# A change to a kernel

A Trainium2 kernel in Tile. Each change is traced through the code before it is run; then its result is given, and at the end why.

## The inputs

From the reference program:

~~~python
D_MODEL = 1024
BATCH = 1
SEQ = 512
DEPTH = 1
N_MEM = 256
D_FF = 2816
NORM_EPS = 1e-6
NEG_INF = -1e30
FORCE_SCORE = 1e4
NSA_HEADS = 8
NSA_GROUPS = 2
NSA_HPG = NSA_HEADS // NSA_GROUPS
NSA_HEAD_DIM = 64
CMP_BLOCK = 32
CMP_STRIDE = 16
CMP_HIDDEN = 256
SEL_BLOCK = 64
SEL_TOPK = 16
WINDOW = 512
WIN_QBLOCK = 128
SEL_QCHUNK = 16
REL_BUCKETS = 32
REL_MAX_DIST = 128
DN_HEADS = 4
DN_HEAD_DIM = 128
DN_CONV = 4
DN_CHUNK = 64
X_HEADS = 4
X_HEAD_DIM = 128
N_BRANCH = 3
NSA_Q = NSA_HEADS * NSA_HEAD_DIM
NSA_KV = NSA_GROUPS * NSA_HEAD_DIM
DN_W = DN_HEADS * DN_HEAD_DIM
X_W = X_HEADS * X_HEAD_DIM
IN_SPLITS = (NSA_Q, 6 * NSA_KV, 3 * NSA_HEADS, 3 * DN_W, DN_HEADS, DN_HEADS, DN_W, X_W)
IN_WIDTH = NSA_Q + 6 * NSA_KV + 3 * NSA_HEADS + 3 * DN_W + 2 * DN_HEADS + DN_W + X_W
kernel_name = "hybrid_nsa_deltanet_memory_macaron_block"
~~~

The reference program's inputs, by name, type and shape:

~~~text
x: float32 [1, 512, 1024]
mem: float32 [1, 256, 1024]
ffn1_pre_norm: float32 [1, 1024]
ffn1_w_gate: float32 [1, 1024, 2816]
ffn1_w_up: float32 [1, 1024, 2816]
ffn1_w_down: float32 [1, 2816, 1024]
ffn1_post_norm: float32 [1, 1024]
mix_pre_norm: float32 [1, 1024]
w_in: float32 [1, 1024, 3872]
cmp_pos_k: float32 [1, 32, 64]
cmp_pos_v: float32 [1, 32, 64]
cmp_k_w1: float32 [1, 2048, 256]
cmp_k_w2: float32 [1, 256, 64]
cmp_v_w1: float32 [1, 2048, 256]
cmp_v_w2: float32 [1, 256, 64]
rel_bias: float32 [32, 8]
dn_conv_w: float32 [1, 4, 1536]
dn_a_log: float32 [1, 4]
dn_dt_bias: float32 [1, 4]
dn_out_norm: float32 [1, 128]
mem_norm: float32 [1, 1024]
w_mem_kv: float32 [1, 1024, 1024]
w_branch_nsa: float32 [1, 512, 1024]
w_branch_dn: float32 [1, 512, 1024]
w_branch_mem: float32 [1, 512, 1024]
w_branch_gate: float32 [1, 1024, 3072]
w_out: float32 [1, 1024, 1024]
mix_post_norm: float32 [1, 1024]
ffn2_pre_norm: float32 [1, 1024]
ffn2_w_gate: float32 [1, 1024, 2816]
ffn2_w_up: float32 [1, 1024, 2816]
ffn2_w_down: float32 [1, 2816, 1024]
ffn2_post_norm: float32 [1, 1024]
~~~

## The kernel

This version passes the check below. Parts that the changes do not touch are left out, as marked.

~~~python
import contextlib
import math
import numpy as np
import concourse.bass as bass
import concourse.tile as tile
from concourse import mybir
from concourse._compat import with_exitstack
F32 = mybir.dt.float32
F32R = mybir.dt.float32r
BF16 = mybir.dt.bfloat16
I32 = mybir.dt.int32
AF = mybir.ActivationFunctionType
OP = mybir.AluOpType
AX = mybir.AxisListType
P = 128
D = 1024
KT = 8
TB = 4
SEQ = 512
NMEM = 256
DFF = 2816
FT = DFF // P
NH = 8
EPS = 1e-6
NEG = -1e30
RL, NJ = 640, 63
RC = RL + 16 * NJ
# ... lines 28 to 34 stand in the diff
        pool = lambda name, **k: ctx.enter_context(tc.tile_pool(name=name, **k))
        self.sp = pool("sp", bufs=2)
        self.cp = pool("cp", bufs=1)
        self.ring, self.ringi = None, 0
        self.nload, self.pool_every = 0, 0
        self.tp = pool("tp", bufs=2)
        self.wp = pool("wp", bufs=1)
        self.wx, self.nx = None, 0
        self.ps = pool("ps", bufs=1, space=bass.MemoryType.PSUM)
        self.dr = pool("dr", bufs=1, space=bass.MemoryType.DRAM)
        nc = self.nc
        wm = self.tp.tile([P, 512], BF16, tag="tmpb", bufs=2, name="wm")
# ... lines 47 to 50 left out
        pw = self.bank("o", "warm")
        for _ in range(PRM.get("warm", 10)):
            nc.tensor.matmul(pw, wm[:, :P], wm, start=True, stop=True)
        self.cst = self.cp.tile([P, C_END], F32, name="cst")
# ... lines 55 to 57 left out
        self.gpre = self.sp.tile([P, 4, KT], F32, name="gpre", bufs=1)
        self.msk = self.sp.tile([P, 9], F32, name="msk", bufs=1)
        nc.sync.dma_start(self.gpre, a["gains_pre"])
        self.x0 = x
# ... lines 62 to 64 left out
    BANKS = dict(mm=2, e=2, s=2, r=1, o=1)
    def mm(self, name="pmm"):
        return self.bank("mm", name)
    def bank4(self, i):
        return [self.bank(t, "acc_" + t) for t in (("mm", "mm", "o", "r"), ("e", "e", "s", "s"))[i]]
    def bank8(self):
        b = lambda t: self.bank(t, "acc_" + t)
        return [b("mm"), b("mm"), b("o"), b("r")], [b("e"), b("e"), b("s"), b("s")]
    WB, WX = (4, 3, 3), (2, 2, 1)
    def wload(self, src, n=512, lo=None):
        nc = self.nc
        wp, (r, h, l) = self.wp, self.WB
        self.nx += 1
        if self.wx is not None and self.nx % 3 == 0:
            wp, (r, h, l) = self.wx, self.WX
        ring = self.ring if self.ring and self.ringi >= 0 else (None, None)
        new = lambda i, tag, dt, bufs: wp.tile([P, n], dt, tag=tag, name=tag, bufs=bufs) if ring[i] is None else ring[i][:, self.ringi % KT]
        raw, hi = new(0, "wraw", F32, r), new(1, "whi", F32R, h)
        if lo is None:
            lo = wp.tile([P, n], F32R, tag="wlo", name="wlo", bufs=l)
        self.ringi += 1
        nc.sync.dma_start(raw, src)
        nc.scalar.copy(hi, raw)
        self.nload += 1
        eng = nc.gpsimd if self.pool_every and self.nload % self.pool_every == 0 else nc.vector
        eng.tensor_tensor(lo, raw, hi.bitcast(F32), op=OP.subtract)
        return hi, lo
    def wload2(self, src):
        return [self.wload(src[:, i * 512 : i * 512 + 512]) for i in range(2)]
    def mm3(self, out, lh, ll, rh, rl, first, last):
        t = self.nc.tensor
        t.matmul(out, lh, rh, start=first, stop=False)
        t.matmul(out, ll, rh, start=False, stop=False)
        t.matmul(out, lh, rl, start=False, stop=last)
    def split(self, hi, lo, src):
        self.nc.scalar.copy(hi, src)
        self.nc.vector.tensor_tensor(lo, src, hi.bitcast(F32), op=OP.subtract)
    def rsqrt(self, ss, n, scale, eps, name):
# ... lines 103 to 105 left out
        v.tensor_scalar(m, ss, float(scale), float(eps), op0=OP.mult, op1=OP.add)
# ... lines 107 to 116 left out
    def norm(self, xs, tbs, spread=False):
        nc = self.nc
        n = len(tbs)
        ss = self.sp.tile([P, n], F32, tag=f"ss{n}", name="ss")
# ... lines 121 to 130 left out
    def transp(self, xs, which, hi, lo, tbs, tags=("e",), ks=range(KT)):
# ... lines 132 to 142 left out
    def normT(self, xs, which, hi, lo, tbs, tags=("e",)):
        self.norm(xs, tbs)
        self.transp(xs, which, hi, lo, tbs, tags)
    def copy(self, eng, out, src):
        (self.nc.scalar.copy if eng == "s" else self.nc.vector.tensor_copy)(out, src)
# ... lines 148 to 152 left out
    def rowscale(self, xs, tbs, RB, engs, tag, after=None):
        nc = self.nc
        n = len(tbs)
        ss = self.sp.tile([P, n], F32, tag=f"ss{n}", name="ss")
# ... lines 157 to 170 left out
        nc.scalar.copy(RB[:, tbs[0] * P : tbs[0] * P + n * P], p)
    def sumsq(self, acc, s2, h, n):
        for i in range(n):
            jk = self.tp.tile([P, 512], BF16, tag="tmpa", bufs=2, name="junk")
            self.nc.scalar.activation(jk, acc[i], AF.Square, accum_out=s2[:, h, i : i + 1])
    def pn_tiles(self):
        return [self.cp.tile([P, 4, 512], F32, tag=t, name=t + "pn") for t in ("mth", "mtl")]
# ... lines 178 to 183 left out
    def postnorm(self, acc, x, gb, sc, tbs, store, tmp, pre=None, s2=None, last=False, spread=False, early=False):
# ... lines 185 to 187 left out
        if s2 is None:
            s2 = self.sp.tile([P, 2, n], F32, tag="s2", name="s2")
            self.sumsq(acc[0], s2, 0, n)
        else:
            s2 = s2[:, :, tbs[0] % s2.shape[2] :][:, :, :n]
        def gain(h):
            for i in range(n):
                if (h, i) not in pre:
                    t = pre[h, i] = tmp()
                    nc.vector.tensor_tensor(t, acc[h][i], gb[:, h], op=OP.mult)
        if last or early:
            gain(0)
        self.sumsq(acc[1], s2, 1, n)
        if early:
            gain(1)
        ss = self.sp.tile([P, n], F32, tag="ssp", name="ssp")
        nc.vector.tensor_tensor(ss, s2[:, 0], s2[:, 1], op=OP.add)
        if last:
            gain(1)
        r = self.rsqrt(ss, n, sc * sc / D, EPS, "rp")
# ... lines 208 to 211 left out
        for i, b in enumerate(tbs):
            for h in range(2):
                c = slice(h * 512, h * 512 + 512)
                if spread:
                    nc.scalar.activation(pre[h, i], pre[h, i], AF.Copy, scale=r[:, i : i + 1])
                    nc.gpsimd.tensor_tensor(x[b][:, c], x[b][:, c], pre[h, i], op=OP.add)
                else:
                    nc.vector.scalar_tensor_tensor(x[b][:, c], pre[h, i], r[:, i : i + 1], x[b][:, c], op0=OP.mult, op1=OP.add)
# ... lines 220 to 223 left out
    def ffn_tile(self, n, f, t, xh, xl, RB, H, banks=None, tags=("mm", "mm"), pre=None):
        nc = self.nc
        w = t.stop - t.start
        pg, pu = banks or (self.bank(tags[0], "pg")[:, :w], self.bank(tags[1], "pu")[:, :w])
        for i, (p, nm) in enumerate(((pg, "g"), (pu, "u"))):
            self.prod_fm(pre[i] if pre else self.wload2(self.a[f"ffn{n}_{nm}"][f]), xh, xl, t, p)
        sg = self.tp.tile([P, SEQ], F32, tag="tmpa", bufs=2, name="sg")[:, :w]
        nc.vector.tensor_tensor(sg, pg, RB[:, t], op=OP.mult)
        nc.scalar.activation(sg, sg, AF.Silu)
        nc.gpsimd.tensor_tensor(sg, sg, RB[:, t], op=OP.mult)
        nc.vector.tensor_tensor(H[:, f, t], sg, pu, op=OP.mult)
    OFFW = 48
    T_B11, T_B21, T_B22, T_T1, T_T2, T_T3, T_T4 = range(7)
    S_A11, S_A12, S_A22, S_S3, S_S1, S_S4, S_S2 = range(7)
    def fast_set(self, tiles):
# ... lines 239 to 276 stand in the diff
        q, s = X
        g, u = self.a[f"ffn{n}_g"][f], self.a[f"ffn{n}_u"][f]
        add = lambda *x: v.tensor_tensor(*x, op=OP.add)
        nc.sync.dma_start(q[:, 0], g[:, :512])
        nc.sync.dma_start(q[:, 3], u[:, :512])
        nc.sync.dma_start(q[:, 2], u[:, 512:])
        nc.sync.dma_start(q[:, 1], g[:, 512:])
        for i in range(3):
            nc.scalar.copy(hi[:, i], q[:, i])
        add(s, q[:, 3:4].to_broadcast([P, 2, 512]), q[:, 0:3:2])
        add(q[:, 3], s[:, 1], q[:, 0])
        v.tensor_tensor(lo[:, :3], q[:, :3], hi[:, :3].bitcast(F32), op=OP.subtract)
        add(q[:, 2], q[:, 3], q[:, 1])
        for i, (x, c) in enumerate(((s, slice(3, 5)), (q[:, 2:], slice(5, 7)))):
            for j in (1, 0) if i else (0, 1):
                nc.scalar.copy(hi[:, c.start + j], x[:, j])
            v.tensor_tensor(lo[:, c], x, hi[:, c].bitcast(F32), op=OP.subtract)
    def fast_tile(self, f, S, T, banks, s7, H):
        nc, v, te = self.nc, self.nc.vector, self.nc.tensor
        hi, lo = S
        a, q7, g, u = banks
        a, q7, u = a[:, :256], q7[:, :256], u[:, :256]
        def prod(out, w, t, start=False):
            th, tl = T[t]
            for k in range(4):
                c = slice(k * P, k * P + P)
                wh, wl = hi[:, w, c], lo[:, w, c]
                m = lambda x, y, **kw: te.matmul(out, x, y, skip_group_check=True, **kw)
                m(wh, th[:, k], start=start and k == 0, stop=False)
                m(wl, th[:, k], start=False, stop=False)
                m(wh, tl[:, k], start=False, stop=k == 3)
        prod(a, self.S_A11, self.T_B11, True)
        nc.scalar.activation(g[:, :256], a, AF.Copy, scale=-1.0)
        prod(q7, self.S_S3, self.T_T3, True)
        prod(a, self.S_S2, self.T_T2)
        nc.scalar.copy(u, a)
        prod(g[:, :256], self.S_A12, self.T_B21)
        nc.scalar.copy(s7, q7)
        prod(a, self.S_S1, self.T_T1)
        nc.scalar.activation(g[:, 256:], a, AF.Copy, scale=-1.0)
        prod(u, self.S_A22, self.T_T4)
        up = self.tp.tile([P, SEQ], F32, tag="tmpb", bufs=2, name="up")
        v.tensor_tensor(up[:, 256:], a, s7, op=OP.add)
        v.tensor_tensor(up[:, :256], u, s7, op=OP.add)
        prod(g[:, 256:], self.S_S4, self.T_B22)
# ... lines 322 to 348 stand in the diff
        n = 4 * len(ws)
        for k in range(n):
            wh, wl = ws[k // 4]
            c = slice((k % 4) * P, (k % 4) * P + P)
# ... lines 353 to 365 stand in the diff
            if step:
                step(k)
            for i in range(1 if k >= kts - lag else len(tbs)):
                mm(i, k)
        for i in range(1, len(tbs)):
            for k in range(kts - lag, kts):
                mm(i, k)
    def load_x(self, src, x=None, after=None, tbs=range(TB)):
        if x is None:
            ts = [self.tp.tile([P, 2, D], F32, tag=t, name=t, bufs=1) for t in ("xa", "xb")]
            x = [ts[b // 2][:, b % 2] for b in range(TB)]
        for b in tbs:
            i = self.nc.sync.dma_start(x[b], src[b * P : (b + 1) * P])
            if after is not None:
                self.order(i, after)
        return x
    def order(self, later, earlier):
        d = mybir.DependencyInfo(mybir.DependencyClass.NoSync, mybir.DependencyReason.DATA)
        self.tc.add_manual_dep(getattr(later, "ins", later), getattr(earlier, "ins", earlier).name, d, reason="order")
    def xt(self):
        return (self.cp.tile([P, KT, SEQ], F32R, tag="xth", name="xth"),
                self.cp.tile([P, KT, SEQ], F32R, tag="xtl", name="xtl"))
    def mem_norm(self):
        mh = self.cp.tile([P, KT, NMEM], F32R, tag="mth", name="mth")
        ml = self.cp.tile([P, KT, NMEM], F32R, tag="mtl", name="mtl")
        xm = self.tp.tile([P, 2, D], F32, tag="xa", name="xm", bufs=1)
# ... lines 392 to 394 left out
    def mem_k(self, h, mh, ml, d):
        p = self.prod_fm(self.wload2(self.a["mem_k"][h]), mh, ml, slice(0, NMEM))
        self.mem_out(p, d[0][:, h * NMEM : (h + 1) * NMEM])
    def mem_out(self, p, d):
        t = self.tp.tile([P, 512], F32, tag="tmpb", name="mkv", bufs=2)[:, : p.shape[1]]
        self.nc.scalar.copy(t, p)
        self.nc.sync.dma_start(d, t)
    def mem_v(self, mh, ml, d):
        pv = [self.mm("pmv0"), self.mm("pmv1")]
        for k in range(KT):
            wh, wl = self.wload(self.a["mem_v"][0, k])
            for b in range(2):
                t = slice(b * P, b * P + P)
                self.mm3(pv[b], mh[:, k, t], ml[:, k, t], wh, wl, k == 0, k == KT - 1)
        for b in range(2):
            self.mem_out(pv[b], d[1][:, b * 512 : (b + 1) * 512])
    def tm_prod(self, wname, n, uh, ul):
        ps = [self.bank(t, "ptm") for t in ("mm", "mm", "o", "r")]
        for k in range(KT):
            wh, wl = self.wload(self.a[wname][k], n)
            for b in range(TB):
                t = slice(b * P, b * P + P)
                self.mm3(ps[b][:, :n], uh[:, k, t], ul[:, k, t], wh, wl, k == 0, k == KT - 1)
        return ps
    def in_vs(self, uh, ul, mp, vt):
# ... lines 420 to 422 left out
        for b in range(TB):
            nc.scalar.copy(sm[:, b], ps[b][:, 256:288])
            nc.scalar.copy(vt[:, b], ps[b][:, :256])
# ... lines 426 to 432 left out
    def dn_scalars(self, sm, mp):
# ... lines 434 to 442 left out
        xa, na, mx, e, z, z2, pl = (t(s) for s in ("xa", "na", "mx", "spe", "spz", "spz2", "spp"))
# ... lines 444 to 447 left out
        v.tensor_scalar(mx, xa, 0.0, None, op0=OP.max)
# ... lines 449 to 492 left out
    def dn_head(self, h, s, y, sc, dp, d):
# ... lines 494 to 507 left out
        ss = dp.tile([P, TB], F32, tag="dss", name="dss", bufs=4)
# ... lines 509 to 520 left out
        T = (dp if s else self.da).tile(T4, F32, tag="qkT"[s::2], name="qkT"[s::2], bufs=4 if s else 1)
# ... lines 522 to 561 left out
        self.nc.vector.tensor_tensor(dst, p, dec, op=OP.mult)
    def dma(self, k):
        return getattr(self.nc, PRM.get("dma", {}).get(k, "sync"))
    def dn_subst(self, h, dp):
        nc, v, g = self.nc, self.nc.vector, self.nc.gpsimd
        NB = 16 * TB
# ... lines 568 to 571 left out
        B = self.da.tile([NB, 2, 16, 16], F32, tag="Bi", name="Bi", bufs=1)
# ... lines 573 to 598 left out
    def dn_level(self, h, k, st, dp):
# ... lines 600 to 607 left out
        for i in range(2):
            p = psb("s", "pt1")[:, :, :64]
            T1.append(dp.tile(T4, F32, tag="T1", name="T1", bufs=2))
# ... lines 611 to 634 left out
    def dn_states(self, h, n, st, nbg, dp, R):
# ... lines 636 to 639 left out
        ps, po, S = R["p"], R["o"], R["S"]
# ... lines 641 to 645 left out
        for i in range(2):
            te.matmul(ps[i][:, 1], st[h + i]["DT"][:, n], st[h + i]["vb"][:, n], start=True, stop=True)
            vns.append(dp.tile([P, P], F32, tag="vn", name="vn", bufs=4))
            (nc.scalar.copy if PRM.get("vnc", "s") == "s" else v.tensor_copy)(vns[i], ps[i][:, 1])
# ... lines 650 to 662 left out
    def dn_out(self, h, po, zg, oh, ol, dp):
        nc, v, te = self.nc, self.nc.vector, self.nc.tensor
        ss = dp.tile([P, 2, TB], F32, tag="oss", name="oss", bufs=2)
# ... lines 666 to 671 left out
            on = dp.tile(self.T4, F32, tag="on", name="on", bufs=2)
# ... lines 673 to 680 left out
    def bias_table(self, room):
        nc = self.nc
        rb = self.sp.tile([33, NH], F32, name="rb", bufs=1)
        nc.gpsimd.memset(rb[32:33], NEG)
        nc.sync.dma_start(rb[:32], self.a["rel_bias"])
        rw = room[:33, 8, :128].rearrange("p (h r) -> p h r", h=NH)
        nc.gpsimd.tensor_copy(rw, rb[:, :, None].to_broadcast([33, NH, 16]))
        dt = self.dr.tile([NH, self.RR, RL], F32, name="dtb")
        dc = self.dr.tile([NH, 16 * NJ], F32, name="dtc")
        n = self.RR // 16
        def part(i):
            o, w = ((0, RL), (RL, 16 * NJ))[i // 2]
            w = w // 2
            c = slice(i % 2 * w, i % 2 * w + w)
            oneh = room[:33, 2 * i, :w]
            nc.sync.dma_start(oneh, self.a["onehot"][:, o + c.start : o + c.stop])
            p = self.bank("or"[i % 2], "prb")[:, :w]
            nc.tensor.matmul(p, rw.rearrange("p h r -> p (h r)"), oneh, start=True, stop=True)
            rp = room[:, 2 * i + 1, :w]
            nc.vector.tensor_copy(rp, p)
            if i < 2:
                nc.sync.dma_start(dt[:, :, c].rearrange("h (r q) x -> (h r) q x", q=n), rp[:, None, :].to_broadcast([P, n, w]))
            else:
                nc.sync.dma_start(dc[:, c], rp[::16])
        return dt, dc, part
# ... lines 706 to 741 left out
            w = self.wp.tile([P, 2, 256], F32, tag="wraw", name="w1", bufs=self.WB[0])
# ... lines 743 to 747 left out
                nc.tensor.matmul(d["ph"][64 * which : 64 * which + 64], Xs[which][:, m].rearrange("p g c -> p (g c)"),
                                 w1[which][:, k], start=m == 0, stop=m == 15)
# ... lines 750 to 849 left out
    def nsa_pt(self, Pm, ap_):
        nc, v, te = self.nc, self.nc.vector, self.nc.tensor
        PT = ap_.tile([P, 1280], F32, tag="PT", name="PT", bufs=2)
        for bank, kbs in enumerate(((0,), (1, 3), (2,))):
# ... lines 854 to 859 left out
            dst = PT[:, bank * 512 : bank * 512 + o]
            (nc.scalar.copy if PRM.get("ptc", "svs")[bank] == "s" else v.tensor_copy)(dst, pt[:, :o])
# ... lines 862 to 870 left out
    def mem_soft(self, h, pr, mq, kT, PT, ap_):
# ... lines 872 to 891 left out
        nc.scalar.copy(PT[:, :, pr * 256 : pr * 256 + 256], pt.rearrange("p (k q) -> p k q", k=2))
    def mem_pv(self, h, PT, vt, oh, ol):
# ... lines 894 to 896 left out
        self.split(oh[:, h], ol[:, h], p)
    def merge_tile(self, br, j, uh, ul, oh, ol, mg, first):
        nc, v = self.nc, self.nc.vector
        pg = self.prod_fm(self.wload2(self.a["w_gate"][br * 8 + j]), uh, ul)
        t = self.tp.tile([P, SEQ], F32, tag="tmpa", bufs=2, name="tg")
        nc.scalar.activation(t, pg, AF.Tanh, scale=0.5)
        pp = self.prod_fm([self.wload(self.a["w_br"][br, j])], oh, ol)
        if first:
            return v.scalar_tensor_tensor(mg[:, j], t, 1.0, pp, op0=OP.add, op1=OP.mult)
        t2 = self.tp.tile([P, SEQ], F32, tag="tmpb", bufs=2, name="tg2")
        v.scalar_tensor_tensor(t2, t, 1.0, pp, op0=OP.add, op1=OP.mult)
        return nc.gpsimd.tensor_tensor(mg[:, j], mg[:, j], t2, op=OP.add)
    def tasks(self, task, order, pool0="", key=""):
        for t in order:
            off = PRM.get("off" + key, {}).get(t, 0)
            self.pool_every = PRM.get("pool" + key, {}).get(t, 2 if pool0 and t[0] not in pool0 else 0)
            with contextlib.ExitStack() as x:
                if off:
                    x.enter_context(self.tc.high_priority(offset=off))
                task[t[0]](*map(int, t[1:]))
    def run(self):
# ... lines 918 to 920 left out
        with tc.tile_pool(name="f1", bufs=1) as fp, contextlib.ExitStack() as x1:
            x = self.x0
            xh, xl = self.xt()
            RB = self.cp.tile([P, SEQ], F32, name="RB")
            H = fp.tile([P, FT, SEQ], F32, name="H")
            pre, last = {0: [], 1: []}, {}
            def feat(i, k):
                last[i] = self.transp(x, 0, xh, xl, (2 * i, 2 * i + 1), PRM["t0"], (2 * k, 2 * k + 1))
            def tile(f, i, tags):
                t = slice(256 * i, 256 * i + 256) if i < 2 else slice(0, 512)
                self.ffn_tile(1, f, t, xh, xl, RB, H, None, (("mm", "mm"), ("o", "r"))[tags], None if f or i else pre)
            def consts():
                nc.sync.dma_start(self.cst[:, P:], a["consts"][:, P:])
                nc.sync.dma_start(self.msk, a["masks"])
            task = {
                "t": feat,
                "w": lambda i, c: pre[i].append(self.wload(a["ffn1_" + "gu"[i]][0][:, c * 512 : c * 512 + 512])),
                "x": lambda: self.load_x(a["x"], x, tbs=(2, 3)),
                "c": consts,
# ... lines 940 to 961 stand in the diff
            dmkv = self.dr.tile([2, P, 1024], F32, name="dmkv")
            uh, ul = self.xt()
            gb = self.post_gain("ffn1_post", 0.5, dw)
            def post(b):
                i = b // 2
                tbs = (b,) if i else (0, 1)
                self.postnorm([h[b % 2 : b % 2 + len(tbs)] for h in acc[i]], x, gb, 1.0, tbs, dx1, tmp, early=i)
            def down(i):
                nonlocal x
                def step(k):
                    self.hsplit(H, Hh, Hl, k, slice(256 * i, 256 * i + 256))
                    if k == 4 and not i:
                        mem.extend(self.mem_norm())
                for h in range(2):
                    if not h:
                        b4 = self.bank4(i)
                        acc.append([b4[:2], b4[2:]])
                    self.down_half(Hh, Hl, "ffn1_d", FT, (2 * i, 2 * i + 1), acc[i][h], h, lor if i and h else (), None if h else step, 256 * i)
                if not i:
                    x = self.load_x(a["x"])
            task = {
                "d": down,
                "p": post,
                "n": lambda i: self.norm(x, (2 * i, 2 * i + 1), bool(PRM.get("sp1", 0) >> i & 1)),
                "t": lambda i: self.transp(x, 1, uh, ul, (2 * i, 2 * i + 1), (("mm", "r"), ("e", "s"))[i]),
# ... lines 987 to 989 left out
            self.tasks(task, PRM["order0"], key="0")
            self.pool_every = 0
        self.wx = None
        with tc.tile_pool(name="mx", bufs=1) as mp:
            big = self.tp.tile([P, 2 * D], F32, tag="xb", name="big", bufs=1)
            zg = self.tp.tile([P, TB, 4, P], F32, tag="xa", name="zg", bufs=1)
            odh = self.cp.tile([P, 4, SEQ], F32R, tag="mth", name="odh")
            odl = self.cp.tile([P, 4, SEQ], F32R, tag="mtl", name="odl")
# ... lines 998 to 1001 left out
            def proj(dst, w, scale=1.0):
                p = self.prod_fm(self.wload2(w), uh, ul)
                nc.scalar.activation(dst, p, AF.Copy, scale=scale)
            with tc.tile_pool(name="cm", bufs=1) as cmp_, tc.tile_pool(name="da", bufs=1) as self.da, tc.tile_pool(name="dn", bufs=1) as dp:
                st, ys, Xs, R, E, sc = [{} for _ in range(4)], {}, {}, [{}, {}], {}, []
# ... lines 1007 to 1010 left out
                task = {
# ... lines 1012 to 1016 left out
                    "h": lambda h, s: self.dn_head(h, s, ys[h, s], sc, dp, st[h]),
                    "r": lambda h: self.dn_rows(h, sc, st[h]),
                    "l": lambda h: self.dn_lt(h, st[h], dp),
                    "k": lambda h: self.dn_qk(h, st[h], dp),
                    "b": lambda i: R[i].update(Dc=self.dn_subst(2 * i, dp)),
                    "e": lambda i: self.dn_double(2 * i, st, R[i]["Dc"], dp),
                    "d": lambda i, k: self.dn_level(2 * i, k, st, dp),
                    "s": lambda i, n: self.dn_states(2 * i, n, st, sc[3], dp, R[i]),
# ... lines 1025 to 1027 left out
                    "f": lambda: E.update(kv=self.compress(E["ph"], cmp_, mp)),
                    "q": lambda i: proj(qT[i], a["w_q"][i], 0.125),
                }
                self.tasks(task, PRM["order"])
# ... lines 1032 to 1034 left out
            with tc.tile_pool(name="at", bufs=1) as ap_:
                ap_.tile([P, PAD], F32, name="pad")
                mg = ap_.tile([P, KT, SEQ], F32, name="mg")
                onh = ap_.tile([P, 4, SEQ], F32R, name="onh")
                onl = ap_.tile([P, 4, SEQ], F32R, name="onl")
                with tc.tile_pool(name="at2", bufs=1) as a2:
# ... lines 1041 to 1043 left out
                    self.qa = self.tp.tile([P, 4, SEQ], F32R, tag="xa", name="qa", bufs=1)
# ... lines 1045 to 1048 left out
                    def bias_cmp():
                        E["CB"] = self.cmp_bias(dc, big[:, 1024 : 1024 + 448].rearrange("p (h m) -> p h m", h=NH), a2)
# ... lines 1051 to 1054 left out
                    def pv(i, br):
                        if br == 0:
                            E["po"] = self.bank("o", "po")
                        self.nsa_pv(i, br, E["po"], [E.pop(("P", i, br, g)) for g in range(2)], vt)
                    def out(i):
                        q = slice(64 * (i % 2), 64 * (i % 2) + 64)
                        te = nc.tensor
                        te.matmul(E["po"], vbd[q], PTc[q, i // 2], start=False, stop=True, skip_group_check=True)
                        self.split(onh[:, i], onl[:, i], E["po"])
# ... lines 1064 to 1070 left out
                    def mem_o(h):
                        if not om:
                            om.extend(self.cp.tile([P, 4, SEQ], F32R, tag=t, name="o" + t) for t in ("mth", "mtl"))
                        self.mem_pv(h, E["A", h], mvt, *om)
                    def merge(br, j):
                        src = ((onh, onl), (odh, odl), om)[br]
                        E["mark"] = self.merge_tile(br, j, uh, ul, *src, mg, j not in done)
                        done.add(j)
                    task = {
                        "K": lambda br: E.update({("K", br): self.k_stack(br, uh, ul, a2)}),
                        "M": merge, "B": bias_cmp, "L": load_mem,
# ... lines 1082 to 1087 left out
                    self.tasks(task, PRM["order2"], "M")
                    mark = E["mark"]
                    self.pool_every = 0
                with tc.tile_pool(name="mo", bufs=1) as ap2:
                    self.tap("mg", mg)
                    mgh = ap2.tile([P, KT, SEQ], F32R, name="mgh")
                    mgl = ap2.tile([P, KT, SEQ], F32R, name="mgl")
                    x = self.load_x(dx1, after=mark)
                    self.ring = (ap2.tile([P, KT, SEQ], F32, name="woraw"), None)
                    b4, c4 = self.bank8()
                    accs = [[b4[:2], b4[2:]], [c4[:2], c4[2:]]]
                    pres = iter([t[:, i] for t in self.pn_tiles() for i in range(4)])
# ... lines 1100 to 1106 stand in the diff
                        E["s", i] = self.sp.tile([P, 2, 2], F32, tag="s2", name="s2")
                        self.sumsq(accs[i][0], E["s", i], 0, 2)
                    def post(i):
                        t = (2 * i, 2 * i + 1)
                        self.postnorm(accs[i], x, E["gb"], 0.5, t, dx2, lambda: next(pres), E.get(("pre", i)), E.get(("s", i)))
                    task = {
                        "s": lambda j: self.split(mgh[:, j], mgl[:, j], mg[:, j]),
                        "d": down, "g": gain, "q": sums, "p": post,
                        "n": lambda i: self.rowscale(x, (2 * i, 2 * i + 1), RB, (PRM.get("sp3", 0) >> i & 1,) * 2, PRM["t3"][i][0]),
                        "t": lambda i: self.transp(x, 3, xh, xl, (2 * i, 2 * i + 1), PRM["t3"][i]),
                    }
                    self.tasks(task, PRM["order3"], key="3")
                    self.ring = None
                    self.pool_every = 0
        with tc.tile_pool(name="f2", bufs=1) as fp, contextlib.ExitStack() as x1:
# ... lines 1122 to 1136 stand in the diff
            self.ringi = -6
            parts = (((0, 1), [b4[:2], b4[2:]]), ((2, 3), [c4[:2], c4[2:]]))
            lor = dw.tile([P, 3, 512], F32R, name="lor")
            lor = [lor[:, i] for i in range(3)]
            lo4 = self.cp.tile([P, 4, 512], F32R, tag="mtl", name="lo4")
            lor += [lo4[:, i] for i in range(4)]
            for tbs, acc in parts:
                for h in range(2):
                    t0 = tbs[0] * P
                    step = (lambda k: self.hsplit(H, Hh, Hl, k, slice(t0, t0 + 256))) if h == 0 else None
                    self.down_half(Hh, Hl, "ffn2_d", FT, tbs, acc[h], h, lor if h and t0 else (), step, t0)
            gb = self.post_gain("ffn2_post", 0.5, dw)
            pre = self.cp.tile([P, 4, 512], F32, tag="mth", name="pre")
            pre = iter([pre[:, i % 4] for i in range(8)])
            tmp = lambda: next(pre)
            (tbs, acc), (_, c) = parts
            self.postnorm(acc, x, gb, 1.0, tbs, self.out, tmp, last=True)
            for i in range(2):
                self.postnorm([c[0][i : i + 1], c[1][i : i + 1]], x, gb, 1.0, (2 + i,), self.out, tmp, last=True, spread=i == 0)
def host_layout(i):
# ... lines 1157 to 1171 left out
    a["gains_pre"] = np.stack([g.reshape(KT, P).T for g in pre], axis=1)
# ... lines 1173 to 1177 left out
    vs = np.concatenate([kv[:, 3], kv[:, 5], w_in[:, 1280:1304], w_in[:, 2844:2848], w_in[:, 2840:2844]], axis=1)
    a["w_vs"] = vs.reshape(KT, P, 288)
# ... lines 1180 to 1187 left out
    a["w_br"] = wb.reshape(3, 4, P, KT, P).transpose(0, 3, 2, 1, 4).reshape(3, KT, P, 512)
    a["w_out"] = wB(i["w_out"][0])
# ... lines 1190 to 1193 left out
    a["cmp_pos"] = np.stack([i[f"cmp_pos_{s}"][0].reshape(16, P).T for s in "kv"])
# ... lines 1195 to 1234 left out
        if TAPS is None or (TAPS and name not in TAPS):
# ... lines 1236 to 1242 left out
~~~

## The check

Each version is built for the chip and then run in the instruction-level simulator with its race detector on. The run must end, and the outputs must be finite and agree with the reference within bounds. A version can fail by a data race, a semaphore race, a deadlock, NaN or inf, wrong values, a read of memory that it has not written, or a refusal by the build. The simulator fills memory that was never written with NaN and refuses most reads of bytes that still belong to an earlier tile. Tile gives a tile its slot at its first write; tiles of one tag take their slots in the order in which the code first writes them, while other ready work may be reordered; a deadlock over slots is found when the kernel is built. The race detector takes semaphore waits and drains, with what follows from them, as order. Queue order serves between TensorE's matmuls and transposes, except in the row-tile case below; on another engine it does not order a compute instruction's write after an earlier compute instruction's read, whatever the distance. It also counts as data races, when nothing orders them, two engines on one PSUM bank and 32-partition quadrant, reads included; two matmuls from different row tiles of one tiling mode into one bank and quadrant; and two Pool instructions in which different Q7 cores both read or both write the same 16 partitions, the cores being counted from each operand's start partition. A wait on an engine's compute instruction covers its earlier compute instructions. Most reads of SBUF or PSUM bytes last written under another tensor's name are refused, padding included.

## Change 1, to the kernel above

~~~diff
--- before.py
+++ after.py
@@ -28,7 +28,7 @@
 C_ID, C_TRI, C_NEG, C_LVL, C_EYE, C_END = 0, 128, 256, 384, 768, 1024
 M_BM, M_HB = 0, 8
 PAD = 88
-PRM = {'order': ['i', 'a', 'w', 'c01', 'h01', 'c00', 'c10', 'c02', 'r0', 'h00', 'h02', 'c12', 'k0', 'h10', 'c22', 'l0', 'c11', 'h11', 'h12', 'r1', 'z', 'k1', 'c21', 'l1', 'h22', 'b0', 'c20', 'h21', 'e0', 'r2', 'h20', 'c32', 'd00', 'l2', 'c31', 'h31', 'k2', 'r3', 'c30', 'd01', 'l3', 'b1', 'd02', 'x0', 's00', 'e1', 'd10', 'h32', 'x1', 'd11', 'h30', 's01', 's02', 's03', 'q0', 'p0', 'o0', 'k3', 'p1', 'q3', 'p2', 'p3', 'd12', 's10', 'p4', 'q1', 'p5', 's11', 'p6', 'p7', 's12', 'q2', 'f', 's13', 'o1'], 'dma': {'l': 'sync', 'b': 'sync', 'd': 'scalar', 'c': 'sync', 'r': 'sync'}, 'off': {'h31': 400, 'h00': 20, 'r1': 50, 'h32': 50, 'h11': 200, 'h12': 200, 'd10': 100, 'A01': 100, 'A10': 100, 'A11': 100, 'A20': 100, 'A31': 100, 'A21': 200, 'x0': 20, 'x1': 20, 'C2': 50, 'L': 200, 'S310': 400, 'S001': 20, 'S311': 400, 'A30': 100, 'r0': 400, 'd02': 20, 's11': 50, 'V20': 400, 'l3': 100, 'q1': 20, 'f': 400, 'l1': 20, 'h20': 100, 'h22': 100, 'r3': 50, 'P010': 100, 'y': 100, 'h02': 50, 'S101': 20, 'A00': 100, 'Q0': 50, 'Q1': 50, 'Q2': 50, 'Q3': 50, 'P110': 400, 'V31': 50, 'd01': 200, 'o0': 400, 'p0': 50, 'p1': 50, 'p2': 50, 'p4': 50, 'p5': 50, 'p6': 50, 'p7': 50, 'b1': 20, 'h01': 100, 'M15': 20, 'P201': 400, 'e0': 100, 'e1': 100, 'o1': 20, 'q0': 50, 'q2': 20, 'h21': 20, 'd11': 50, 'p3': 50}, 'ph': 'e', 'po': 'ss', 'xpd': (0, 1, 2), 'order2': ['K1', 'K0', 'B', 'M10', 'C3', 'Q0', 'C0', 'Q1', 'S000', 'S001', 'P001', 'C1', 'P000', 'S010', 'C2', 'S011', 'V00', 'P010', 'S100', 'P011', 'S110', 'Q2', 'V01', 'P100', 'S101', 'W0', 'P101', 'S111', 'Q3', 'M12', 'V10', 'P110', 'S200', 'P111', 'S210', 'V11', 'P200', 'M14', 'S201', 'M15', 'P201', 'S211', 'W1', 'V20', 'P210', 'M11', 'P211', 'V21', 'S301', 'S300', 'W2', 'P301', 'S311', 'P300', 'L', 'M13', 'S310', 'G0', 'V30', 'P310', 'G2', 'M16', 'P311', 'V31', 'W3', 'A00', 'M00', 'M17', 'A01', 'G1', 'U0', 'A10', 'M05', 'A11', 'G3', 'A30', 'A31', 'U1', 'U3', 'M03', 'A20', 'A21', 'U2', 'M07', 'M22', 'M02', 'M20', 'M24', 'M06', 'M27', 'M21', 'M01', 'M26', 'M23', 'M04', 'M25'], 'order0': ['d0', 'p0', 'n0', 't0', 'd1', 'k2', 'k0', 'p2', 'p3', 'k1', 'n1', 'v', 'k3', 't1'], 'order3': ['s2', 's3', 's7', 's6', 's1', 's5', 's0', 's4', 'd01', 'd00', 'g', 'p0', 'd10', 'n0', 't0', 'd11', 'p1', 'n1', 't1'], 't3': (('mm', 'r'), ('e', 's')), 'pool': {'W2': 2, 's13': 3, 'k0': 0, 'k1': 0, 'k2': 0, 'k3': 2, 'p3': 1, 'C0': 0, 'C1': 0, 'C2': 0, 'C3': 2, 'S310': 0, 'L': 3, 'd11': 3, 'p0': 1, 'p1': 1, 'p2': 1, 'p4': 2, 'p5': 1, 'p6': 1, 'p7': 1, 'S311': 0, 'h01': 0, 'h00': 0, 'h02': 0, 'h10': 0, 'h11': 0, 'h12': 0, 'h22': 0, 'h21': 0, 'h20': 0, 'h31': 0, 'h30': 3, 'h32': 0, 'i': 2, 'P011': 2, 'c21': 0, 'd01': 2, 'S000': 0, 'S001': 0, 'S010': 0, 'S011': 0, 'S100': 0, 'S101': 0, 'S110': 0, 'S111': 0, 'S200': 0, 'S201': 0, 'S210': 0, 'S211': 0, 'S300': 0, 'S301': 0, 'M24': 2, 'G2': 2, 'A01': 0, 'M10': 2, 'M15': 2, 'M12': 2, 'M14': 2, 'M13': 2, 'M17': 2, 'M11': 2, 'M16': 2, 'M23': 0, 'M27': 3, 'M01': 2, 'M00': 2, 'M03': 0, 'M07': 2, 'M06': 0, 'M22': 2, 'M04': 2, 'M20': 2, 'M26': 3, 'M02': 0, 'M21': 2, 'M25': 2, 'M05': 2, 'c11': 1, 'o1': 3, 'P000': 2, 'P001': 1, 'P010': 2, 'P100': 2, 'P101': 2, 'P110': 2, 'P111': 2, 'P200': 2, 'P201': 2, 'P210': 2, 'P211': 2, 'P301': 0, 'P300': 2, 'P310': 2, 'P311': 2, 'c12': 0, 'b1': 1, 'x0': 0, 'x1': 0, 'V21': 0, 'c30': 0, 'c01': 0, 'c02': 0, 'c00': 0, 'c10': 0, 'c22': 0, 'c20': 0, 'c31': 0, 'c32': 0, 's01': 3, 'A31': 0, 'd12': 0, 'y': 2, 'G0': 2, 'G1': 2, 'G3': 2, 'U3': 0, 'W3': 2, 'r1': 2, 's12': 3, 'U2': 0, 'Q0': 2, 'Q1': 2, 'Q2': 2, 'Q3': 1, 's00': 3, 's02': 2, 's03': 3, 's10': 3, 's11': 3, 'e1': 2, 'd00': 1, 'U0': 0, 'U1': 0, 'l2': 0}, 'pool3': {'d00': 3, 'd01': 3, 'd10': 3, 'd11': 3, 'p1': 2, 't1': 3, 't0': 3, 's5': 2, 's7': 2, 's1': 2, 's0': 2, 's3': 2, 's6': 2, 's2': 2, 's4': 2, 'q0': 1}, 'pool0': {}, 'off0': {'p3': 20, 'n1': 50, 't1': 100}, 'off3': {'s1': 20, 's5': 200, 'g': 200, 't0': 400}, 'tt': ('e', 's'), 'order_s': ['t00', 'w10', 'w00', 't01', 't02', 'w01', 't03', 'w11', 'R0', 'F000', 'x', 't13', 'F101', 't10', 't11', 'F200', 't12', 'R1', 'c', 'F110', 'F211', 'F011'], 't0': ('e', 's'), 'rs': ((0, 1), (0, 0)), 'ra': (1, 1), 'warm': 8, 'pools': {'F000': 0, 'F101': 2, 'F200': 2, 'F011': 2, 'F110': 2, 'F211': 2, 'w10': 0, 'w11': 0, 't00': 0, 't01': 0, 't02': 0, 't03': 0, 't13': 0, 't10': 0, 't11': 0, 't12': 0, 'w00': 0, 'w01': 0}, 'ptc': 'vvs', 'cva': 'v', 'offs': {'t13': 100, 'R1': 400}, 'vnc': 's', 'sp3': 0, 'hsc': 'vv', 'sf2': 4, 'psc': 'vvvv', 'sp1': 0, 'vbs': 'v', 't1c': 'vs'}
+PRM = {'order': ['i', 'a', 'w', 'c01', 'h01', 'c00', 'c10', 'c02', 'r0', 'h00', 'h02', 'c12', 'k0', 'h10', 'c22', 'l0', 'c11', 'h11', 'h12', 'r1', 'z', 'k1', 'c21', 'l1', 'h22', 'b0', 'c20', 'h21', 'e0', 'r2', 'h20', 'c32', 'l2', 'c31', 'd00', 'h31', 'k2', 'r3', 'c30', 'd01', 'l3', 'b1', 'd02', 'x0', 's00', 'e1', 'd10', 'h32', 'x1', 'd11', 'h30', 's01', 's02', 's03', 'q0', 'p0', 'o0', 'k3', 'p1', 'q3', 'p2', 'p3', 'd12', 's10', 'p4', 'q1', 'p5', 's11', 'p6', 'p7', 's12', 'q2', 'f', 's13', 'o1'], 'dma': {'l': 'sync', 'b': 'sync', 'd': 'scalar', 'c': 'sync', 'r': 'sync'}, 'off': {'h31': 400, 'h00': 20, 'r1': 50, 'h32': 50, 'h11': 200, 'h12': 200, 'd10': 100, 'A01': 100, 'A10': 100, 'A11': 100, 'A20': 100, 'A31': 100, 'A21': 200, 'x0': 20, 'x1': 20, 'C2': 50, 'L': 200, 'S310': 400, 'S001': 20, 'S311': 400, 'A30': 100, 'r0': 400, 'd02': 20, 's11': 50, 'V20': 400, 'l3': 100, 'q1': 20, 'f': 400, 'l1': 20, 'h20': 100, 'h22': 100, 'r3': 50, 'P010': 100, 'y': 100, 'h02': 50, 'S101': 20, 'A00': 100, 'Q0': 50, 'Q1': 50, 'Q2': 50, 'Q3': 50, 'P110': 400, 'V31': 50, 'd01': 200, 'o0': 400, 'p0': 50, 'p1': 50, 'p2': 50, 'p4': 50, 'p5': 50, 'p6': 50, 'p7': 50, 'b1': 20, 'h01': 100, 'M15': 20, 'P201': 400, 'e0': 100, 'e1': 100, 'o1': 20, 'q0': 50, 'q2': 20, 'h21': 20, 'd11': 50, 'p3': 50}, 'ph': 'e', 'po': 'ss', 'xpd': (0, 1, 2), 'order2': ['K1', 'K0', 'B', 'M10', 'C3', 'Q0', 'C0', 'Q1', 'S000', 'S001', 'P001', 'C1', 'P000', 'S010', 'C2', 'S011', 'V00', 'P010', 'S100', 'P011', 'S110', 'Q2', 'V01', 'P100', 'S101', 'W0', 'P101', 'S111', 'Q3', 'M12', 'V10', 'P110', 'S200', 'P111', 'S210', 'V11', 'P200', 'M14', 'S201', 'M15', 'P201', 'S211', 'W1', 'V20', 'P210', 'M11', 'P211', 'V21', 'S301', 'S300', 'W2', 'P301', 'S311', 'P300', 'L', 'M13', 'S310', 'G0', 'V30', 'P310', 'G2', 'M16', 'P311', 'V31', 'W3', 'A00', 'M00', 'M17', 'A01', 'G1', 'U0', 'A10', 'M05', 'A11', 'G3', 'A30', 'A31', 'U1', 'U3', 'M03', 'A20', 'A21', 'U2', 'M07', 'M22', 'M02', 'M20', 'M24', 'M06', 'M27', 'M21', 'M01', 'M26', 'M23', 'M04', 'M25'], 'order0': ['d0', 'p0', 'n0', 't0', 'd1', 'k2', 'k0', 'p2', 'p3', 'k1', 'n1', 'v', 'k3', 't1'], 'order3': ['s2', 's3', 's7', 's6', 's1', 's5', 's0', 's4', 'd01', 'd00', 'g', 'p0', 'd10', 'n0', 't0', 'd11', 'p1', 'n1', 't1'], 't3': (('mm', 'r'), ('e', 's')), 'pool': {'W2': 2, 's13': 3, 'k0': 0, 'k1': 0, 'k2': 0, 'k3': 2, 'p3': 1, 'C0': 0, 'C1': 0, 'C2': 0, 'C3': 2, 'S310': 0, 'L': 3, 'd11': 3, 'p0': 1, 'p1': 1, 'p2': 1, 'p4': 2, 'p5': 1, 'p6': 1, 'p7': 1, 'S311': 0, 'h01': 0, 'h00': 0, 'h02': 0, 'h10': 0, 'h11': 0, 'h12': 0, 'h22': 0, 'h21': 0, 'h20': 0, 'h31': 0, 'h30': 3, 'h32': 0, 'i': 2, 'P011': 2, 'c21': 0, 'd01': 2, 'S000': 0, 'S001': 0, 'S010': 0, 'S011': 0, 'S100': 0, 'S101': 0, 'S110': 0, 'S111': 0, 'S200': 0, 'S201': 0, 'S210': 0, 'S211': 0, 'S300': 0, 'S301': 0, 'M24': 2, 'G2': 2, 'A01': 0, 'M10': 2, 'M15': 2, 'M12': 2, 'M14': 2, 'M13': 2, 'M17': 2, 'M11': 2, 'M16': 2, 'M23': 0, 'M27': 3, 'M01': 2, 'M00': 2, 'M03': 0, 'M07': 2, 'M06': 0, 'M22': 2, 'M04': 2, 'M20': 2, 'M26': 3, 'M02': 0, 'M21': 2, 'M25': 2, 'M05': 2, 'c11': 1, 'o1': 3, 'P000': 2, 'P001': 1, 'P010': 2, 'P100': 2, 'P101': 2, 'P110': 2, 'P111': 2, 'P200': 2, 'P201': 2, 'P210': 2, 'P211': 2, 'P301': 0, 'P300': 2, 'P310': 2, 'P311': 2, 'c12': 0, 'b1': 1, 'x0': 0, 'x1': 0, 'V21': 0, 'c30': 0, 'c01': 0, 'c02': 0, 'c00': 0, 'c10': 0, 'c22': 0, 'c20': 0, 'c31': 0, 'c32': 0, 's01': 3, 'A31': 0, 'd12': 0, 'y': 2, 'G0': 2, 'G1': 2, 'G3': 2, 'U3': 0, 'W3': 2, 'r1': 2, 's12': 3, 'U2': 0, 'Q0': 2, 'Q1': 2, 'Q2': 2, 'Q3': 1, 's00': 3, 's02': 2, 's03': 3, 's10': 3, 's11': 3, 'e1': 2, 'd00': 1, 'U0': 0, 'U1': 0, 'l2': 0}, 'pool3': {'d00': 3, 'd01': 3, 'd10': 3, 'd11': 3, 'p1': 2, 't1': 3, 't0': 3, 's5': 2, 's7': 2, 's1': 2, 's0': 2, 's3': 2, 's6': 2, 's2': 2, 's4': 2, 'q0': 1}, 'pool0': {}, 'off0': {'p3': 20, 'n1': 50, 't1': 100}, 'off3': {'s1': 20, 's5': 200, 'g': 200, 't0': 400}, 'tt': ('e', 's'), 'order_s': ['t00', 'w10', 'w00', 't01', 't02', 'w01', 't03', 'w11', 'R0', 'F000', 'x', 't13', 'F101', 't10', 't11', 'F200', 't12', 'R1', 'c', 'F110', 'b0', 'F211', 'b1', 'F011', 'b2', 'b3'], 't0': ('e', 's'), 'rs': ((0, 1), (0, 0)), 'ra': (1, 1), 'warm': 8, 'pools': {'F000': 0, 'F101': 2, 'F200': 2, 'F011': 2, 'F110': 2, 'F211': 2, 'w10': 0, 'w11': 0, 't00': 0, 't01': 0, 't02': 0, 't03': 0, 't13': 0, 't10': 0, 't11': 0, 't12': 0, 'w00': 0, 'w01': 0}, 'ptc': 'vvs', 'cva': 'v', 'offs': {'t13': 100, 'R1': 400}, 'vnc': 's', 'sp3': 0, 'hsc': 'vv', 'sf2': 4, 'psc': 'vvvv', 'sp1': 0, 'vbs': 'v', 't1c': 'vs'}
 class Body:
     def __init__(self, ctx, tc, a, out, tap):
         self.tc, self.nc, self.a, self.out, self.tap = tc, tc.nc, a, out, tap
@@ -239,38 +239,42 @@
         n, o = 7 * 512, self.OFFW
         h, l = tiles if len(tiles) > 1 else (tiles[0], tiles[0][:, n:])
         return [x[:, o : o + n].rearrange("p (q c) -> p q c", q=7) for x in (h, l)]
-    def fast_tokens(self, xh, xl, RB, hi, lo, room):
+    def fast_tokens(self, xh, xl, RB, room):
         nc, v = self.nc, self.nc.vector
         T4 = [P, 4, 256]
         b11, b21, b22, t1, t2, t3, t4, b12 = f = [room[:, 2 * i : 2 * i + 2].rearrange("p a (b t) -> p (a b) t", t=256) for i in range(8)]
         def quarter(dst, i, j, neg=False):
             c = (slice(None), slice(4 * i, 4 * i + 4), slice(256 * j, 256 * j + 256))
-            nc.gpsimd.tensor_tensor(dst, xh[c].bitcast(F32), xl[c].bitcast(F32), op=OP.add)
+            v.tensor_tensor(dst, xh[c].bitcast(F32), xl[c].bitcast(F32), op=OP.add)
             rb = RB[:, None, 256 * j : 256 * j + 256].to_broadcast(T4)
             if neg:
                 v.scalar_tensor_tensor(dst, dst, -1.0, rb, op0=OP.mult, op1=OP.mult)
             else:
                 v.tensor_tensor(dst, dst, rb, op=OP.mult)
-        def split(i):
-            nc.scalar.copy(hi[:, i], f[i])
-            v.tensor_tensor(lo[i], f[i], hi[:, i].bitcast(F32), op=OP.subtract)
-        def one():
-            quarter(b12, 0, 1)
-            quarter(b11, 0, 0, True)
-            v.tensor_tensor(t1, b12, b11, op=OP.add)
-            quarter(b22, 1, 1)
-            v.tensor_tensor(t3, b12, b22, op=OP.subtract)
-            quarter(b21, 1, 0)
-        def two():
-            split(0)
-            v.tensor_tensor(t2, b22, t1, op=OP.subtract)
-            split(5)
-            v.tensor_tensor(t4, b21, t2, op=OP.subtract)
-            split(4)
-        def three():
-            for i in (1, 3, 6, 2):
-                split(i)
-        return [[(hi[:, i], lo[i]) for i in range(7)], one, two, three]
+        def split(*js):
+            for i in js:
+                nc.scalar.copy(self.thi[:, i], f[i])
+                v.tensor_tensor(self.tlo[i], f[i], self.thi[:, i].bitcast(F32), op=OP.subtract)
+        def step(k):
+            if k < 4:
+                quarter((b11, b21, b12, b22)[k], k % 2, k // 2, k == 0)
+            elif k == 4:
+                v.tensor_tensor(t1, b12, b11, op=OP.add)
+                v.tensor_tensor(t3, b12, b22, op=OP.subtract)
+            elif k == 5:
+                v.tensor_tensor(t2, b22, t1, op=OP.subtract)
+                v.tensor_tensor(t4, b21, t2, op=OP.subtract)
+            else:
+                split(*((0, 5), (4, 1, 3), (6, 2))[k - 6])
+        return step
+    def fast_homes(self, st):
+        self.sets = [self.fast_set([st.tile([P, 2 * 7 * 512 + 64], F32R, name="fset")])]
+        self.quads = [st.tile([P, 4, 512], F32, name=f"fq{i}") for i in range(2)]
+        self.sums = st.tile([P, 2, 512], F32, name="fs")
+        self.s7 = [st.tile([P, 256], F32, name=f"s7{i}") for i in range(2)]
+        self.thi = st.tile([P, 7, 4, 256], F32R, name="thi")
+        lo = [p.tile([P, 2, 4, 256], F32R, tag=t, name="t" + t, bufs=1) for p, t in ((self.tp, "xa"), (self.tp, "xb"), (self.cp, "mth"), (self.cp, "mtl"))]
+        self.tlo = [lo[i // 2][:, i % 2] for i in range(7)]
     def fast_load(self, n, f, S, X):
         nc, v = self.nc, self.nc.vector
         hi, lo = S
@@ -322,27 +326,21 @@
         sg = self.tp.tile([P, SEQ], F32, tag="tmpa", bufs=2, name="sg")
         nc.scalar.activation(sg, g, AF.Silu)
         v.tensor_tensor(H[:, f], sg, up, op=OP.mult)
-    def fast_phase(self, n, f0, xh, xl, RB, H, st):
-        sets = [self.fast_set([st.tile([P, 2 * 7 * 512 + 64], F32R, name="fset")])]
-        hi = st.tile([P, 7, 4, 256], F32R, name="thi")
-        quads = [st.tile([P, 4, 512], F32, name=f"fq{i}") for i in range(2)]
-        sums = st.tile([P, 2, 512], F32, name="fs")
-        s7 = [st.tile([P, 256], F32, name=f"s7{i}") for i in range(2)]
-        lo = [p.tile([P, 2, 4, 256], F32R, tag=t, name="t" + t, bufs=1) for p, t in ((self.tp, "xa"), (self.tp, "xb"), (self.cp, "mth"), (self.cp, "mtl"))]
-        T, *steps = self.fast_tokens(xh, xl, RB, hi, [lo[i // 2][:, i % 2] for i in range(7)], H[:, FT - 16 :])
-        steps[0]()
+    def fast_phase(self, n, f0, xh, xl, RB, H, step):
         banks = [[self.bank(t, "s" + t) for t in ("mm", "r" if i else "o", "e", "s")] for i in range(2)]
         for i in range(2):
             self.ffn_tile(n, f0 + i, slice(0, SEQ), xh, xl, RB, H, banks[i][2:])
-            steps[1 + i]()
-        self.fast_load(n, f0 + 2, sets[0], (quads[0], sums))
-        sets.append(self.fast_set([self.cp.tile([P, KT * SEQ], F32R, tag=g, name="f" + g) for g in ("xth", "xtl")]))
-        self.fast_load(n, f0 + 3, sets[1], (quads[1], sums))
+            if not i:
+                step(8)
+        self.fast_load(n, f0 + 2, self.sets[0], (self.quads[0], self.sums))
+        self.sets.append(self.fast_set([self.cp.tile([P, KT * SEQ], F32R, tag=g, name="f" + g) for g in ("xth", "xtl")]))
+        self.fast_load(n, f0 + 3, self.sets[1], (self.quads[1], self.sums))
+        T = [(self.thi[:, i], self.tlo[i]) for i in range(7)]
         for f in range(f0 + 2, FT):
             i = f % 2
-            self.fast_tile(f, sets[i], T, banks[i], s7[i], H)
+            self.fast_tile(f, self.sets[i], T, banks[i], self.s7[i], H)
             if f + 2 < FT:
-                self.fast_load(n, f + 2, sets[i], (quads[i], sums))
+                self.fast_load(n, f + 2, self.sets[i], (self.quads[i], self.sums))
     def prod_fm(self, ws, xh, xl, t=slice(0, 512), p=None):
         if p is None:
             p = self.mm("pfm")[:, : t.stop - t.start]
@@ -353,13 +351,13 @@
             self.mm3(p, wh[:, c], wl[:, c], xh[:, k, t], xl[:, k, t], k == 0, k == n - 1)
         return p
     def hsplit(self, H, Hh, Hl, k, t):
-        self.split(Hh[:, k], Hl[:, k], H[:, k, t])
+        self.split(Hh[:, k], Hl[k], H[:, k, t])
     def down_half(self, Hh, Hl, wname, kts, tbs, acc, h, lor=(), step=None, t0=0):
         lag = len(lor) and len(lor) + 1
         ws = {}
         def mm(i, k):
             t = slice(tbs[i] * P - t0, tbs[i] * P - t0 + P)
-            self.mm3(acc[i], Hh[:, k, t], Hl[:, k, t], *ws[k], k == 0, k == kts - 1)
+            self.mm3(acc[i], Hh[:, k, t], Hl[k][:, t], *ws[k], k == 0, k == kts - 1)
         for k in range(kts):
             lo = lor[k - kts + lag - 1] if k > kts - lag else None
             ws[k] = self.wload(self.a[wname][h, k], lo=lo)
@@ -940,22 +938,30 @@
                 "R": lambda i: self.rowscale(x, (2 * i, 2 * i + 1), RB, PRM["rs"][i], "es"[i], PRM["ra"][i] and last.get(i)),
                 "F": tile,
             }
-            with tc.tile_pool(name="wx0", bufs=1) as self.wx:
+            with tc.tile_pool(name="wx0", bufs=1) as self.wx, tc.tile_pool(name="rm", bufs=1) as st:
+                dt, dc, part = self.bias_table(st.tile([P, 9, SEQ], F32, name="room"))
+                step = task["b"] = self.fast_tokens(xh, xl, RB, H[:, FT - 16 :])
                 self.tasks(task, PRM["order_s"], key="s")
                 self.pool_every = 0
-                f0 = int(max(t[1] for t in PRM["order_s"] if t[0] == "F")) + 1
-                dt, dc, part = self.bias_table(H[:, 6:])
-                for i in range(4):
-                    part(i)
-                while f0 % 2:
-                    tile(f0, 2, 0)
-                    f0 += 1
+                part(0)
+                part(1)
+                tile(3, 2, 0)
+                step(4)
+                part(2)
+                part(3)
+                tile(4, 2, 0)
+                step(5)
             self.wx = None
             with tc.tile_pool(name="st1", bufs=1) as st:
-                self.fast_phase(1, f0, xh, xl, RB, H, st)
+                self.fast_homes(st)
+                step(6)
+                tile(5, 2, 0)
+                step(7)
+                self.fast_phase(1, 6, xh, xl, RB, H, step)
+            self.wx = x1.enter_context(tc.tile_pool(name="wx1", bufs=1))
             dw = x1.enter_context(tc.tile_pool(name="dw1", bufs=1))
-            self.wx = x1.enter_context(tc.tile_pool(name="wx1", bufs=1))
-            Hh, Hl = (dw.tile([P, FT, 256], F32R, name="H" + c) for c in "hl")
+            Hh, *Hl = (dw.tile([P, n, 256], F32R, name=f"H{i}") for i, n in enumerate((FT, FT // 2, FT // 2)))
+            Hl = [x[:, k] for x in Hl for k in range(FT // 2)]
             mem, acc = [], []
             lor = [dw.tile([P, 512], F32R, tag="lor", name="lor", bufs=3) for _ in range(3)]
             tmp = lambda: self.tp.tile([P, 512], F32, tag="tmpb", bufs=2, name="pn")
@@ -1100,7 +1106,7 @@
                     xh, xl = self.xt()
                     E = {}
                     def down(i, h):
-                        self.down_half(mgh, mgl, "w_out", KT, (2 * i, 2 * i + 1), accs[i][h], h)
+                        self.down_half(mgh, [mgl[:, k] for k in range(KT)], "w_out", KT, (2 * i, 2 * i + 1), accs[i][h], h)
                     def gain():
                         E["gb"] = self.post_gain("mix_post", 1.0, ap2)
                     def sums(i):
@@ -1122,15 +1128,28 @@
             H = fp.tile([P, FT, SEQ], F32, name="H")
             n = PRM["sf2"]
             with tc.tile_pool(name="wx2", bufs=1) as self.wx:
-                for t in (slice(0, 256), slice(256, 512)):
+                step = self.fast_tokens(xh, xl, RB, H[:, FT - 16 :])
+                for i, t in enumerate((slice(0, 256), slice(256, 512))):
                     for f in range(n):
                         self.ffn_tile(2, f, t, xh, xl, RB, H, None, ("o", "r") if f % 2 else ("mm", "mm"))
+                        if i and f > 1:
+                            step(f - 2)
+                step(2)
+                step(3)
+                self.ffn_tile(2, 4, slice(0, SEQ), xh, xl, RB, H)
+                step(4)
             self.wx = None
             with tc.tile_pool(name="st2", bufs=1) as st:
-                self.fast_phase(2, n, xh, xl, RB, H, st)
+                step(5)
+                self.fast_homes(st)
+                step(6)
+                self.ffn_tile(2, 5, slice(0, SEQ), xh, xl, RB, H)
+                step(7)
+                self.fast_phase(2, 6, xh, xl, RB, H, step)
+            self.wx = x1.enter_context(tc.tile_pool(name="wx3", bufs=1))
             dw = x1.enter_context(tc.tile_pool(name="dw2", bufs=1))
-            self.wx = x1.enter_context(tc.tile_pool(name="wx3", bufs=1))
-            Hh, Hl = (dw.tile([P, FT, 256], F32R, name="H" + c) for c in "hl")
+            Hh, *Hl = (dw.tile([P, n, 256], F32R, name=f"H{i}") for i, n in enumerate((FT, FT // 2, FT // 2)))
+            Hl = [x[:, k] for x in Hl for k in range(FT // 2)]
             x = self.load_x(dx2)
             b4, c4 = self.bank8()
             self.ring = (self.cp.tile([P, KT, SEQ], F32, tag="xth", name="ringr"), self.cp.tile([P, KT, SEQ], F32R, tag="xtl", name="ringh"))
~~~

### Trace

1. The diff, hunk by hunk.
   - `PRM`: `'order'` moves `'d00'` behind `'l2', 'c31'`; `'order_s'` gains `b0` to `b3`.
   - `fast_tokens`: it returns one `step(k)` for k 0 to 8; quarters add on VectorE; it writes `self.thi` and `self.tlo`.
   - `fast_homes`: it makes the set, quads, sums, s7, `thi`, and the low tiles in tags xa, xb, mth, mtl.
   - `fast_phase`: it takes `step` and calls `step(8)`.
   - `hsplit`, `down_half`: `Hl` becomes a list of slices.
   - `run`, f1: new pool `rm` with a `[P, 9, SEQ]` room, explicit steps, tiles 3, 4, 5, fast phase from 6; pools `wx1` and `dw1` swap; `Hl` is split in two.
   - w_out: `mgl` is passed as a list.
   - `run`, f2: the same with sf2 = 4.

2. Token layout. `H[:, FT - 16 :]` is H rows 6 to 21, two rows per view: b11 at 6-7, b21 at 8-9, b22 at 10-11, t1 at 12-13, t2 at 14-15, t3 at 16-17, t4 at 18-19, b12 at 20-21. Are the quarters the same ones? `(b11, b21, b12, b22)[k], k % 2, k // 2, k == 0` gives b11 (0,0,neg), b21 (1,0), b12 (0,1), b22 (1,1). The removed `one()` had exactly these. Step 4 makes t1 and t3, step 5 makes t2 and then t4; each operand is written earlier.

3. Is every view split once, before use? Step 6 splits 0 and 5, step 7 splits 4, 1, 3, and step 8 splits 6, 2. That is all seven, matching `T = [(self.thi[:, i], self.tlo[i]) for i in range(7)]`. Low homes: 0 and 1 in xa, 2 and 3 in xb, 4 and 5 in mth, 6 in mtl. The unused half of mtl is never read.

4. Does an H row overwrite a live view? Tiles 0 to 5 write rows 0 to 5, outside the room. `ffn_tile(n, 6)` writes row 6, part of b11. Readers of b11 are t1 (step 4) and split 0 (step 6), both earlier in code. `step(8)` then reads rows 18-19 and 10-11. Tile 7 writes row 7. The fast loop starts at 8 and writes b21's row, last read in step 7. Dependency tracking orders each write after those reads; no view is needed after step 8.

5. Are the inputs ready at `b0` to `b3`? `b0` and `b1` read columns 0:256 of xh, xl, RB, written by t00 to t03 and `R0`. `b2` and `b3` read columns 256:512, from t10 to t13 and `R1`. In `order_s`, `R1` precedes `F110`, and `b0` follows that. `tasks` calls `task["b"](0)`, and the key is set before `tasks` runs. In f2, steps 0 and 1 run at i=1 with f=2, 3, and 2 and 3 after the loop; xh and RB were finished in the previous phase.

6. Do the low tiles deadlock on slots? xa and xb belong to x, bufs=1. `fast_homes` requests them, and the first write is in step 6, after the last printed transp and rowscale of x. The reload `x = self.load_x(a["x"])` comes after the fast loop. Nothing between `fast_homes` and step 6 needs the old x, so each slot has an earlier releaser. In f2 the pn tiles on mth/mtl are also consumed before. The second set takes xth/xtl anew, first written by `fast_load(n, f0 + 3, ...)`; the last readers of xh are tiles 6 and 7, earlier in code.

7. Loop trips. f0=6: f=8 uses set 0, bank set 0 and loads 10; f=9 uses set 1 and loads 11; f=21 uses set 1 and loads nothing, since 23 < 22 is false. Quads follow the same parity as the loads of 8 and 9. H rows 0 to 21 are each written: f1 F tasks cover 0, 1, 2 in both halves, then 3, 4, 5, 6, 7, then 8 to 21. f2: 0 to 3 in halves, 4, 5, 6, 7, then 8 to 21.

8. Bias room. `part(i)` uses indices 2i and 2i+1 up to 7, and `rw` uses index 8; nine rows suffice. Widths are 320 and 504, both at most 512. Matmul reads 33 partitions of `oneh` and `rw`, both written on 33. `rp` is written on 128 partitions by the copy. All four parts are called within `rm`. Does moving the Pool copy earlier break core ordering? `memset(rb[32:33])` starts at partition 32, and the copy that starts at 0 reads it, so a tracked dependency joins them. Against other Pool work the memset had no data dependency in the old place either; the neighbours now depend on hidden lines, a residual risk.

9. Space. `rm` takes 9·2048 = 18432 bytes beside wx0's 5·2048 = 10240, 28672 in all. The later st1 is 28928 + 16384 + 4096 + 2048 + 28672 = 80128, unchanged, over the same H. The new peak lies below it. `Hl` is 2·11264 = 22528, as before.

10. `Hl` as a list. `Hh, *Hl` unpacks sizes 22, 11, 11; the comprehension gives 22 slices of [P, 256] and its `x` stays local. `Hl[k][:, t]` with t within 256 is right; in w_out, `mgl[:, k]` is 512 wide with t0=0, tbs to 3, so t ends at 512. `step(k)` writes `Hl[k]` before `mm(i, k)` at h=0, k 0 to 21; h=1 rereads them.

11. Weight ring phase. Extra ffn tiles shift `self.nx % 3`. Can the lagged pass now starve? With lag 4 and bufs 3 in wp plus 2 in wx for whi, any four consecutive loads put 2 or 3 in wp and at most 2 in wx. Only one lo of the four comes from the pools. In f2, lag 8 uses the eight ring slots, and one pooled lo. Initial `w` preloads precede any change in count: nx 1 to 4 put three in wp and one in wx, as before.

12. PSUM. `part` uses o and r, tiles 3 to 5 use mm, tiles 6 and 7 use e and s. Splits add no PSUM access. New VectorE quarters are SBUF tensors starting at partition 0, float32, legal.

13. `d00` behind `l2` and `c31`. Could `l2` hold a slot that `d00` must free? `dn_lt` and the start of `dn_level` are left out. `l2` already stood before `d01` and `d02`, so tiles of heads 0 and 1 living to those levels already had their last reads behind it in the code. A tile last accessed in `d00` could matter if `l2` or `c31` needs its slot; no printed line shows one.

14. Weighing: no certain fault appears. The riskiest new access is tile 6's write of row 6 over b11; it closes because `split(0)` runs in step 6 before `fast_phase`. Remaining doubt lies in slot order around `d00` and Pool neighbours of the moved bias set-up. The forecast is a pass.

Verdict before the run: it passes the check (chance of passing: 82 in 100).

### Result

The version passed the check.

## Why change 1 passed

A near version deadlocked:

~~~text
DeadlockException: Deadlock detected!
Tile whi_2897 (needed by I-2900, InstTensorCopy from kernel.py::87) is waiting for a slot of tag 'whi' (without tag= or offset=, a tile's tag is its name) of pool 'wp' (bufs=3); all of that tag's slots are held by whi_2776, whi_2790, whi_2818.
Tile wraw_2980 (needed by I-2983, InstDMACopy from kernel.py::86) is waiting for a slot of tag 'wraw' (without tag= or offset=, a tile's tag is its name) of pool 'wp' (bufs=4); all of that tag's slots are held by wraw_2896, wraw_2924, wraw_2938, wraw_2966.
[cut]
~~~

From that version to this one (the hunks that bear on the fault; one other is left out):

~~~diff
--- before.py
+++ after.py
@@ -961,5 +961,5 @@
             self.wx = x1.enter_context(tc.tile_pool(name="wx1", bufs=1))
             dw = x1.enter_context(tc.tile_pool(name="dw1", bufs=1))
-            Hh, *Hl = (dw.tile([P, n, 256], F32R, name="H") for n in (FT, FT // 2, FT // 2))
+            Hh, *Hl = (dw.tile([P, n, 256], F32R, name=f"H{i}") for i, n in enumerate((FT, FT // 2, FT // 2)))
             Hl = [x[:, k] for x in Hl for k in range(FT // 2)]
             mem, acc = [], []
@@ -1149,5 +1149,5 @@
             self.wx = x1.enter_context(tc.tile_pool(name="wx3", bufs=1))
             dw = x1.enter_context(tc.tile_pool(name="dw2", bufs=1))
-            Hh, *Hl = (dw.tile([P, n, 256], F32R, name="H") for n in (FT, FT // 2, FT // 2))
+            Hh, *Hl = (dw.tile([P, n, 256], F32R, name=f"H{i}") for i, n in enumerate((FT, FT // 2, FT // 2)))
             Hl = [x[:, k] for x in Hl for k in range(FT // 2)]
             x = self.load_x(dx2)
~~~

The delicate place is `Hh, *Hl`: three untagged tiles of `dw`, opened with `bufs=1`. The message states the rule: "without tag= or offset=, a tile's tag is its name". A shared tag shares its slots. The passing line uses `name=f"H{i}"`, so tags H0, H1 and H2 each own one slot, in both `dw1` and `dw2`.

With `name="H"` three tiles compete for one slot. `hsplit` at k = 0 writes `Hh[:, 0]`, which takes the slot, and then `Hl[0]`, which needs it. `Hh` cannot be released, because `mm3` still reads it up to k = 21, and the first `mm3` also reads `Hl[0]`. The matmuls that read `Hl` therefore never run and the weight tiles they read are never freed.

That fits the printed part: `whi` waits with all three `wp` slots held, and `wraw` waits with all four held, at the DMA and copy of `wload`. These are likely downstream. The message is cut and its printed part names no H tile, and one other hunk between the two versions is not printed. The changes were not run apart, but the H collision deadlocks by the code alone.

On a chip. No chip run of this version is shown, and a pass in the simulator leaves that open.

The trace in hindsight. The forecast was right, but no step reached the naming risk. Step 10 checked unpacking (22, 11, 11), indices and write order, and step 9 the bytes, 2·11264 = 22528. Neither asked which tag the three tiles get, so the line `name=f"H{i}"` went unmentioned, and step 14 put the riskiest access at row 6 instead. Step 11 asked about `whi` starvation only from ring phase and lag. Step 13 and the Pool-neighbour doubt of step 8 rested on left-out lines; the pass settles both for this build and simulator run.

To carry over. When one tile is split into several made in a loop or comprehension inside a `bufs=1` pool, without a larger `bufs=` of their own, check that each live tile has its own name or tag, since an untagged tile's tag is its name and all of one name would share one slot.
